# A change to a kernel

A Trainium2 kernel in raw Bass. Each change is traced through the code before it is run; then its result is given, and at the end why.

## The inputs

From the reference program:

~~~python
D_MODEL = 1024
BATCH = 1
SEQ = 1024
DEPTH = 1
DEC_BATCH = 1
DEC_SEQ = 64
PAST_LEN = 1024
CHUNK = 64
QUERY_BLOCK = 128
MIX_WIDTH = D_MODEL
RET_HEADS = 4
RET_HEAD_DIM = MIX_WIDTH // 2 // RET_HEADS
RET_WIDTH = RET_HEADS * RET_HEAD_DIM
RET_ROPE_THETA = 10000.0
ATT_HEADS = 8
ATT_HEAD_DIM = (MIX_WIDTH - RET_WIDTH) // ATT_HEADS
ATT_WIDTH = ATT_HEADS * ATT_HEAD_DIM
ATT_KV_HEADS = 2
ATT_ROT_DIM = ATT_HEAD_DIM // 4
ATT_ROPE_THETA = 500000.0
IDX_HEADS = 8
IDX_DIM = 64
IDX_ROT_DIM = IDX_DIM // 4
MAX_TOPK = 256
NORM_EPS = 1e-6
SPLIT_SIZES = (RET_WIDTH, RET_WIDTH, RET_WIDTH, RET_WIDTH,
               ATT_WIDTH, ATT_KV_HEADS * ATT_HEAD_DIM, ATT_KV_HEADS * ATT_HEAD_DIM, ATT_WIDTH,
               IDX_HEADS * IDX_DIM, IDX_DIM, IDX_HEADS)
D_IN = sum(SPLIT_SIZES)
SPLIT_POINTS = tuple(sum(SPLIT_SIZES[:i + 1]) for i in range(len(SPLIT_SIZES) - 1))
kernel_name = "hybrid_retention_dsa_stream_step"
_drawn_inputs = setup_inputs
def setup_inputs(seed: int = 0) -> dict:
    key = jax.random.key(seed)
    ks = jax.random.split(key, 11)
    f32 = jnp.float32
    return {
        'x_prompt': jax.random.normal(ks[0], (BATCH, SEQ, D_MODEL), f32),
        'x_sample': jax.random.normal(ks[1], (DEC_BATCH, DEC_SEQ, D_MODEL), f32),
        'state_ret': 0.05 * jax.random.normal(ks[2], (DEPTH, DEC_BATCH, RET_HEADS, RET_HEAD_DIM, RET_HEAD_DIM), f32),
        'cache_k': jax.random.normal(ks[3], (DEPTH, DEC_BATCH, PAST_LEN, ATT_KV_HEADS, ATT_HEAD_DIM), f32),
        'cache_v': jax.random.normal(ks[4], (DEPTH, DEC_BATCH, PAST_LEN, ATT_KV_HEADS, ATT_HEAD_DIM), f32),
        'cache_kidx': jax.random.normal(ks[5], (DEPTH, DEC_BATCH, PAST_LEN, IDX_DIM), f32),
        'norm_g': 1.0 + 0.05 * jax.random.normal(ks[6], (DEPTH, D_MODEL), f32),
        'w_in': jax.random.normal(ks[7], (DEPTH, D_MODEL, D_IN), f32) * (D_MODEL ** -0.5),
        'ret_gn_g': 1.0 + 0.05 * jax.random.normal(ks[8], (DEPTH, RET_WIDTH), f32),
        'w_out': jax.random.normal(ks[9], (DEPTH, MIX_WIDTH, D_MODEL), f32) * (MIX_WIDTH ** -0.5),
        'final_g': 1.0 + 0.05 * jax.random.normal(ks[10], (D_MODEL,), f32),
    }
def setup_inputs(seed=0):
    import zlib
    import numpy as np
    out = dict(_drawn_inputs(seed))
    spreads = {}
    factors = {'ret_gn_g': 3.006, 'cache_k': 2.672}
    for name, (base, spread) in spreads.items():
        noise = np.random.default_rng([zlib.crc32(name.encode()), seed]).standard_normal(out[name].shape)
        drawn = base * np.exp(spread * noise) if base else spread * noise
        out[name] = __import__('jax').numpy.asarray(drawn.astype(out[name].dtype))
    for name, factor in factors.items():
        out[name] = (out[name] * factor).astype(out[name].dtype)
    return out
~~~

## The kernel

This version passes the check below. Parts that the changes do not touch are left out, as marked.

~~~python
from contextlib import ExitStack
from math import erf, sqrt
import numpy as np
import concourse.bass as bass
from concourse import mybir
F32 = mybir.dt.float32
F32R = mybir.dt.float32r
BF16 = mybir.dt.bfloat16
ALU = mybir.AluOpType
ACT = mybir.ActivationFunctionType
AX_X = mybir.AxisListType.X
P = 128
D = 1024
KD = D // P
SEQ, DEC, PAST = 1024, 64, 1024
CHUNK = 64
NT = SEQ // P
TILES = NT + 1
SAMPLE = NT
RH, RD = 4, 128
AH, HD, KVH = 8, 64, 2
IH = 8
# ... lines 23 to 26 left out
BW = 512
# ... lines 28 to 56 left out
    order, last, exps = scores(0) + scores(1) + [("exp", 0, 0)], None, 1
# ... lines 58 to 99 left out
PRODUCTS = 3 * KD
# ... lines 101 to 103 left out
    before = done = AHEAD.get(t, 0)
# ... lines 105 to 129 left out
def constants():
# ... lines 131 to 145 left out
    first = (m < DEC) & (n < 2 * DEC)
# ... lines 147 to 171 left out
def hybrid_stream_step(nc, x_prompt, x_sample, state_ret, cache_k, cache_v, cache_kidx, norm_g, w_in,
# ... lines 173 to 184 left out
    k_out, v_out = (a.rearrange("t h d -> t (h d)") for a in (k_out, v_out))
    ks_out, vs_out, is_out = (a[0, 0] for a in (k_s, v_s, kidx_s))
# ... lines 187 to 193 stand in the diff
            size = int(np.prod(shape[1:])) * (2 if dt == BF16 else 4)
            where = place if at is None else at
            t = nc.alloc_sbuf_tensor_at(name, shape, dt, offset=where[0])
            where[0] += (size + 31) // 32 * 32
            return t
        SLOTS = 4
        where_slots, w_bytes = place[0], KD * BW * 4
        w_hi = [sb(f"w_hi{s}", [P, KD, BW], F32R) for s in range(SLOTS)]
        w_lo = [sb(f"w_lo{s}", [P, KD, BW], F32R) for s in range(SLOTS)]
        EARLY = 4
        at = [where_slots + (SLOTS - 1) * w_bytes]
        early = [sb(f"early{g}", [P, EARLY, BW], at=at) for g in range(2)]
        at = [where_slots + (2 * SLOTS - 1) * w_bytes]
# ... lines 207 to 214 left out
        rope_t = sb("rope_t", [P, TILES, 2 * ROT])
# ... lines 216 to 218 left out
        group_sq = sb("group_sq", [P, 4])
        rstd = sb("rstd", [P, 4])
# ... lines 221 to 229 stand in the diff
        kiT_hi, kiT_lo = (sb(f"kiT_{x}", [P, NK], F32R) for x in ("hi", "lo"))
        v_sb = sb("v_sb", [P, TILES, KVH * HD])
# ... lines 232 to 255 left out
        at = [phase_start]
        rq_row, rk_row, rv_row = (sb(f"{x}_row", [P, RH, RD], at=at) for x in ("rq", "rk", "rv"))
        rtmp = sb("rtmp", [P, RH, RD], at=at)
# ... lines 259 to 261 left out
        state = sb("state", [P, RH, RD], at=at)
        dec_t, start_t, dec_s = (sb(n, [P, RH, P], at=at) for n in ("dec_t", "start_t", "dec_s"))
        ro = sb("ro", [P, RH, RD], at=at)
        gn_t = sb("gn_t", [P, BW], at=at)
        rot_r = sb("rot_r", [P, 4, RD // 2], at=at)
        gate = sb("gate", [P, D], at=at)
# ... lines 268 to 275 stand in the diff
        bank = [ctx.enter_context(nc.psum_tensor(f"bank{b}", [P, BW], F32)) for b in range(NB)]
        filled = [ctx.enter_context(nc.semaphore(f"filled{b}")) for b in range(NB)]
        drained = [ctx.enter_context(nc.semaphore(f"drained{b}")) for b in range(NB)]
        def sem(name):
            return ctx.enter_context(nc.semaphore(name))
# ... lines 281 to 293 left out
        xn_ready = sem("xn_ready")
        xT_stored = sem("xT_stored")
# ... lines 296 to 301 stand in the diff
        q_roped = sem("q_roped")
        kv_roped = sem("kv_roped")
# ... lines 304 to 325 left out
        ro_stored = sem("ro_stored")
# ... lines 327 to 336 left out
        use = {}
        turn = [0]
        def take(key, b=None):
# ... lines 340 to 396 left out
        def of(key):
            return bank[bank_use(key)[0]]
        def wait_filled(eng, key):
            b, n = bank_use(key)
            eng.wait_ge(filled[b], n + 1)
        def wait_drained(eng, key):
            b, n = bank_use(key)
            eng.wait_ge(drained[b], n + 1)
        def wait_free(eng, key):
            b, n = bank_use(key)
            if not (isinstance(n, int) and n == 0):
                eng.wait_ge(drained[b], n)
        def fills(key):
            return filled[bank_use(key)[0]], 1
# ... lines 411 to 426 left out
        def hi_no(s, phase, t):
            if isinstance(t, int) and (s, phase, t) in hi_at:
                return hi_at[s, phase, t]
            return hi_o + int(s[-1]) + 2 * t + 1
# ... lines 431 to 454 left out
        def half_rows(a):
            return slice(a * HD, (a + 1) * HD)
# ... lines 457 to 468 left out
            return 1 + t if what == "y" else t
        def power_no(what, t):
# ... lines 471 to 476 stand in the diff
        def slot_items(slot, what):
            return [(slot, what, k) for k in range(KD)]
        items = (slot_items(0, "iq") + slot_items(1, "kv") + slot_items(2, "aq") + slot_items(3, "rq")
                 + [(None, "ci", b) for b in range(2)]
                 + slot_items(0, "rk") + slot_items(2, "rv") + slot_items(1, "rg")
                 + slot_items(3, "ag") + slot_items(0, "wo0") + slot_items(2, "wo1"))
        COLS = {"iq": [(C_IQ, 0, BW)], "kv": [(C_IK, 0, HD), (C_AK, HD, 2 * KVH * HD), (C_IW, HD + 2 * KVH * HD, IH)],
# ... lines 484 to 490 left out
        def staged_at(i):
            slot, w, _ = items[i]
# ... lines 493 to 500 left out
        for slot, w, k in items:
# ... lines 502 to 506 left out
        SLOT = {w: slot for slot, w, _ in items}
        WIDTH = {w: sum(c[2] for c in COLS[w]) for w in COLS}
# ... lines 509 to 516 left out
        def _(sp):
            def load(i):
                slot, w, k = items[i]
# ... lines 520 to 530 left out
                else:
                    rows = wo_rows if w.startswith("wo") else w_rows
                    for src, dst, n in COLS[w]:
                        sp.dma_start(buf[:, dst:dst + n], rows[:, k, src:src + n]).then_inc(done, 16)
            def load_early(w):
                for k in range(0, KD, EARLY):
# ... lines 537 to 543 left out
                    if i >= 4 * EARLY:
                        _, w2, k2 = items[i - 3 * EARLY - 1]
                        sp.wait_ge(w_split, split_no[w2, k2])
# ... lines 547 to 549 left out
            def load_x(t):
                wait_filled(sp, ("x1", "A", t - 1))
                for half in range(2):
                    src = xs if t == SAMPLE else xp[t * P + half * DEC:t * P + (half + 1) * DEC, :]
                    sp.dma_start(xin[half * DEC:(half + 1) * DEC, :], src).then_inc(x_in, 16)
            def load_cached_keys(g):
                wait_filled(sp, ("turn_ck", 0, 1) if g else ("x1", "A", SAMPLE))
                for to in range(2):
                    sp.dma_start(xin[:].rearrange("p (b a d) -> p b a d", a=2, d=HD)[:, :, to, :],
# ... lines 559 to 565 stand in the diff
                    if isinstance(t, int) and (phase, t) == ("R", 0):
                        if half == 0:
                            wait_filled(sp, ("aq", "A", SAMPLE))
                            sp.wait_ge(xT_stored, 16 * TILES)
                    elif half == 0:
                        sp.wait_ge(xT_half_used, spill_no(phase, t))
                    elif isinstance(t, int) and (phase, t) == ("O", 1):
# ... lines 573 to 584 stand in the diff
                    sp.wait_ge(y_stored, 32 * t)
                for half in range(2):
                    src = xp[bass.ds(t * P + half * DEC, DEC), :]
                    sp.dma_start(y_row[half * DEC:(half + 1) * DEC, :], src).then_inc(y_in, 16)
            def load_y_sample():
                sp.wait_ge(mixed_ready, 2 * TILES)
                for half in range(2):
                    sp.dma_start(gate[half * DEC:(half + 1) * DEC, :], xs).then_inc(y_last_in, 16)
# ... lines 593 to 636 left out
        def _(pe):
            def turn_x(t):
                pe.wait_ge(xn_ready, t + 1)
                for half in range(2):
                    key = (f"x{half}", "A", t)
                    wait_free(pe, key)
                    for j in range(4):
                        k = 4 * half + j
                        mm = pe.transpose(of(key)[:, j * P:(j + 1) * P], xin[:, k * P:(k + 1) * P], ident[:])
                    mm.then_inc(*fills(key))
            def product(key, slot, width, hi, lo, w=None, part=(0, PRODUCTS), x=None, last=False):
                if part[0] == 0:
                    wait_free(pe, key)
                out = of(key)[:, 0:width]
                for i in range(*part):
                    k, which = i // 3, i % 3
                    if x and which == 0 and k % 4 == 0:
                        if x[0] == "first":
                            pe.wait_ge(xT_0_in, 16)
                        elif x[0] == "spill":
                            pe.wait_ge(xT_in[k // 4], 16 * (x[1] + 1))
                        else:
                            wait_drained(pe, (f"{x[0]}{k // 4}", *x[1:]))
                    if w and which == 0:
                        pe.wait_ge(w_split, split_no[w, k])
                    mm = pe.matmul(out, (lo if which == 2 else hi)[:, k, :],
                                   (w_lo if which == 1 else w_hi)[slot][:, k, 0:width],
                                   start=(i == 0), stop=(i == PRODUCTS - 1))
                    if last and i == PRODUCTS // 2 - 1:
# ... lines 666 to 673 stand in the diff
                for j in range(n):
                    mm = pe.transpose(of(key)[:, j * P:(j + 1) * P], rows[:, j * P:(j + 1) * P], ident[:])
                mm.then_inc(*fills(key))
            def turn_heads(key, row, heads):
                wait_free(pe, key)
                for j, h in enumerate(heads):
                    mm = pe.transpose(of(key)[:, j * P:(j + 1) * P], row[:, h].rearrange("p a d -> p (a d)"), ident[:])
                mm.then_inc(*fills(key))
# ... lines 682 to 739 left out
            def attend(t):
# ... lines 741 to 743 left out
                for kind, h, n in attention_order(t):
# ... lines 745 to 765 left out
                    else:
# ... lines 767 to 771 left out
                        for j, (blk, rows) in enumerate(groups_of(t)[n]):
                            last = blk == len([1 for g in groups_of(t) for _ in g]) - 1
                            mm = pe.matmul(of(("attended", t))[:, h * HD:(h + 1) * HD],
# ... lines 775 to 798 left out
            def retain(t, st, ahead, first=False):
# ... lines 800 to 808 left out
                for h in range(RH):
                    mm = pe.matmul(of(key)[:, h * P:(h + 1) * P], rkT[:, h, :], rqT[:, h, :], start=True, stop=True)
# ... lines 811 to 815 left out
                for h in range(RH):
                    mm = pe.matmul(of(key)[:, h * RD:(h + 1) * RD], kd_row[:, h, :], rv_row[:, h, :],
                                   start=True, stop=True)
                mm.then_inc(*fills(key))
# ... lines 820 to 825 left out
                else:
                    wait_drained(pe, ("kv", "R", t - 1))
                wait_drained(pe, ("scores", "R", t))
                key = ("out", "R", t)
                wait_free(pe, key)
                for h in range(RH):
                    out = of(key)[:, h * RD:(h + 1) * RD]
                    pe.matmul(out, rqdT[:, h, :], st[:, h, :], start=True, stop=False)
                    mm = pe.matmul(out, rsT[:, h, :], rv_row[:, h, :], start=False, stop=True)
# ... lines 835 to 840 stand in the diff
                retain(t, state, (lambda: project_r("q", t + 1), lambda: project_r("k", t + 1),
                                  lambda: project_r("v", t + 1)), first)
# ... lines 843 to 857 stand in the diff
            retain(SAMPLE, state_s, (lambda: gate_r(0, True), lambda: None, lambda: gate_a(0, True)))
            def turn_mixed(t):
                for half in range(2):
                    pe.wait_ge(mixed_ready, 2 * t + half + 1)
                    turn_rows((f"turn{half}", "O", t), mixed[:, half * BW:(half + 1) * BW], 4)
            def out_tile(t, first=False, gates=True, t_last=False):
                if gates:
                    gate_r(t + 1)
# ... lines 866 to 871 stand in the diff
                        turn_mixed(SAMPLE)
            out_tile(0, first=True)
            with pe.Fori(1, NT - 1) as t:
                out_tile(t)
            out_tile(NT - 1, t_last=True)
            out_tile(SAMPLE, gates=False)
        @block.scalar
        def _(act):
# ... lines 880 to 889 left out
            def hi(key, dst, src=None):
                wait_filled(act, key)
                act.copy(dst, of(key)[:] if src is None else src).then_inc(hi_ready, 1)
# ... lines 893 to 895 left out
            def square_x(t):
                act.wait_ge(x_in, 32 * (t + 1))
                act.activation(probs[1][:, 0:D], xin[:], ACT.Square, accum_out=x_sq[:, 0:1]).then_inc(x_squared, 1)
# ... lines 899 to 904 left out
            def hi_cached_keys(g):
                for half in range(2):
                    key = ("turn_ck", g, half)
                    wait_filled(act, key)
                    ins = act.copy(kT_hi[:, g, half * BW:(half + 1) * BW], of(key)[:])
                ins.then_inc(hi_ready, 1)
            def hi_x(t):
# ... lines 912 to 918 stand in the diff
                elif name == "aq":
                    key = ("aq", "A", t)
# ... lines 921 to 923 left out
                    act.copy(aq_row[:].rearrange("p h d -> p (h d)"), of(key)[:]).then_inc(*drains(key))
                elif name == "iq":
# ... lines 926 to 929 left out
                    act.copy(q_row[:].rearrange("p h d -> p (h d)"), of(key)[:]).then_inc(*drains(key))
                elif name == "kv":
# ... lines 932 to 937 left out
                    act.copy(iw_row[:], of(key)[:, 5 * HD:KVW]).then_inc(rowed, 1)
# ... lines 939 to 957 left out
            def attend(t):
                for kind, h, g in copy_order(t):
# ... lines 960 to 967 left out
                    elif kind == "turn":
# ... lines 969 to 974 left out
                        if full:
                            ins = act.copy(pT[n % 2][:, 0:len(full), :],
# ... lines 977 to 1008 left out
            for t in range(TILES):
# ... lines 1010 to 1022 left out
                if searched(t):
                    n = keys_of(t)
                    if t == SAMPLE:
                        for c, (a, b) in enumerate(chunks_of(t)):
                            wait_filled(act, ("fold", c))
                            act.copy(idx[:, a:b], of(("fold", c))[:, 0:b - a]).then_inc(*drains(("fold", c)))
# ... lines 1029 to 1042 left out
                if t + 2 < TILES:
                    square_x(t + 2)
                if 2 <= t <= 5:
# ... lines 1046 to 1051 stand in the diff
                if not (isinstance(t, int) and t == 0):
                    wait_filled(act, ("out", "R", t - 1))
                act.copy(rv_row[:].rearrange("p h d -> p (h d)"), of(key)[:]).then_inc(*drains(key))
            def turned(t):
                key = ("turn_q", "R", t)
                wait_filled(act, key)
                act.copy(rqT[:].rearrange("p h d -> p (h d)"), of(key)[:]).then_inc(*drains(key))
                key = ("turn_k", "R", t)
                wait_filled(act, key)
                act.copy(rkT[:].rearrange("p h d -> p (h d)"), of(key)[:]).then_inc(*drains(key))
            def square(t):
                key = ("out", "R", t)
                wait_filled(act, key)
                if not (isinstance(t, int) and t == 0):
                    act.wait_ge(ro_stored, 16 * t)
                for h in range(RH):
                    ins = act.activation(ro[:, h, :], of(key)[:, h * RD:(h + 1) * RD], ACT.Square,
                                         accum_out=group_sq[:, h:h + 1])
                ins.then_inc(squared, 1)
# ... lines 1071 to 1078 left out
            for k in range(6, KD):
                round_w("rg", k)
            with act.Fori(1, NT - 1) as t:
                turned(t)
# ... lines 1083 to 1091 stand in the diff
            turned(SAMPLE)
            for k in range(6, KD):
                round_w("ag", k)
            for k in range(4):
                round_w("wo0", k)
            def gates(t):
                for half, name in enumerate(("rg", "ag")):
                    key = (name, "O", t)
                    wait_filled(act, key)
                    if not (isinstance(t, int) and t == 0):
                        act.wait_ge(mixed_ready, 2 * t - 1 + half)
                    act.activation(gate[:, half * BW:(half + 1) * BW], of(key)[:], ACT.Silu)\
# ... lines 1104 to 1110 stand in the diff
                round_w("wo0", k)
            hi_mixed(0)
# ... lines 1113 to 1123 stand in the diff
                i = item_no[w, k]
                dve.wait_ge(w_rounded, split_no[w, k])
                g = ones8 if w.startswith("wo") else g_in
                dve.scalar_tensor_tensor(
                    out=w_lo[SLOT[w]][:, k, 0:WIDTH[w]], in0=raw(i)[:, 0:WIDTH[w]],
# ... lines 1129 to 1133 left out
            def mean_square(no):
# ... lines 1135 to 1138 left out
                dve.scalar_tensor_tensor(out=mean2[:], in0=parts[:, :, 2], scalar=4.0 / D, in1=mean2[:],
                                         op0=ALU.mult, op1=ALU.add).then_inc(stat_done, 1)
                dve.wait_ge(stat_done, STAT * no + 3)
                dve.tensor_reduce(mean_sq[:, 0:1], mean2[:], AX_X, ALU.add).then_inc(stat_done, 1)
# ... lines 1143 to 1153 left out
            def lo(key, hi_index, dst, hi, src=None):
                dve.wait_ge(hi_ready, hi_index)
                dve.tensor_tensor(dst, of(key)[:] if src is None else src, hi.bitcast(F32), ALU.subtract)\
                   .then_inc(*drains(key))
            def lo_queries(name, t, dst):
                key = (name, "A", t)
                for a in range(2):
                    dve.wait_ge(hi_ready, hi_no(f"{name}{a}", "A", t))
                    ins = dve.tensor_tensor(packed(t, dst, a, half_rows(1 - a)), turned_heads(t, key, a),
                                            packed(t, dst, a, half_rows(a)).bitcast(F32), ALU.subtract)
                ins.then_inc(*drains(key))
# ... lines 1165 to 1167 left out
            def lo_cached_keys(g):
                dve.wait_ge(hi_ready, hi_no(f"ck{g}", "A", SAMPLE))
                for half in range(2):
                    c = slice(half * BW, (half + 1) * BW)
                    key = ("turn_ck", g, half)
                    dve.tensor_tensor(kT_lo[:, g, c], of(key)[:], kT_hi[:, g, c].bitcast(F32), ALU.subtract)\
                       .then_inc(*drains(key))
# ... lines 1175 to 1182 stand in the diff
                ins.then_inc(topk_step, 1)
                dve.wait_ge(topk_step, steps[0])
            def add_index(t):
                dve.wait_ge(kv_roped, t + 1)
                for kind, h, c in index_order(t):
# ... lines 1188 to 1194 left out
                    if h == 0:
                        ins = dve.tensor_scalar(idx[:, a:b], of(key)[:, 0:b - a], iw_s[:, 0:1], None, ALU.mult)
                    else:
                        wait_drained(dve, ("index", h - 1, c, t))
                        ins = dve.scalar_tensor_tensor(out=idx[:, a:b], in0=of(key)[:, 0:b - a],
# ... lines 1200 to 1337 left out
            for t in range(TILES):
# ... lines 1339 to 1341 left out
                else:
                    between("turn", 1)
                    choose(0)
                lo_queries("turn_aq", t, aqT)
                if 2 <= t <= 5:
                    for k in range(2 * t - 4, 2 * t - 2):
# ... lines 1348 to 1356 stand in the diff
                dve.tensor_tensor(row[:].rearrange("p h (a d) -> p (h a) d", a=2),
                                  of(key)[:].rearrange("p (g d) -> p g d", d=half), both, ALU.mult)
                tm = rtmp[:].rearrange("p h (a d) -> p h a d", a=2)
                ro_ = row[:].rearrange("p h (a d) -> p h a d", a=2)
                for a in range(2):
                    ins = dve.tensor_tensor(tm[:, :, a, :], x[:, :, 1 - a, :], sin.broadcast_to([P, RH, half]), ALU.mult)
                ins.then_inc(*drains(key))
                wait_drained(dve, key)
                dve.tensor_tensor(ro_[:, :, 0, :], ro_[:, :, 0, :], tm[:, :, 0, :], ALU.subtract)
                dve.tensor_tensor(ro_[:, :, 1, :], ro_[:, :, 1, :], tm[:, :, 1, :], ALU.add).then_inc(ready, 1)
            def rotate_q(t):
                dve.wait_ge(rot_in, 16 * (t + 1))
                if not (isinstance(t, int) and t == 0):
                    wait_filled(dve, ("turn_q", "R", t - 1))
                    dve.wait_ge(rk_ready, t)
                rotate(t, "q", rq_row, 0, rq_ready)
            def rotate_k(t):
                if not (isinstance(t, int) and t == 0):
                    wait_filled(dve, ("turn_k", "R", t - 1))
# ... lines 1376 to 1385 left out
            def retain(t, st, length):
# ... lines 1387 to 1389 left out
                for h in range(RH):
                    ins = dve.scalar_tensor_tensor(out=st[:, h, :], in0=st[:, h, :],
# ... lines 1392 to 1398 left out
                for h in range(RH):
                    ins = dve.scalar_tensor_tensor(out=ro[:, h, :], in0=of(key)[:, h * RD:(h + 1) * RD],
# ... lines 1401 to 1403 left out
            def retain_tile(t):
                rotate_q(t + 1)
                decay_scores(t, dec_t)
                rotate_k(t + 1)
                retain(t, state, P)
# ... lines 1409 to 1424 left out
            with dve.Fori(1, NT - 1) as t:
                retain_tile(t)
            rotate_q(SAMPLE)
            decay_scores(NT - 1, dec_t)
            rotate_k(SAMPLE)
# ... lines 1430 to 1435 stand in the diff
            for k in range(6, KD):
                split_w("ag", k)
            for k in range(4):
                split_w("wo0", k)
            retain(SAMPLE, state_s, DEC)
            def mix(t):
                dve.wait_ge(mix_in, 32 * (t + 1))
                for half_, name in enumerate(("rg", "ag")):
                    s = slice(half_ * BW, (half_ + 1) * BW)
                    wait_drained(dve, (name, "O", t))
                    dve.tensor_tensor(mixed[:, s], mixed[:, s], gate[:, s], ALU.mult).then_inc(mixed_ready, 1)
# ... lines 1447 to 1454 stand in the diff
                else:
                    dve.wait_ge(y_in, 32 * (t + 1))
                for half_ in range(2):
                    s = slice(half_ * BW, (half_ + 1) * BW)
                    key = (f"y{half_}", "O", t)
# ... lines 1460 to 1465 stand in the diff
                dve.wait_ge(rstd_ready, power_no("y", t) + 1)
                for half_ in range(2):
                    s = slice(half_ * BW, (half_ + 1) * BW)
                    dve.scalar_tensor_tensor(out=row[:, s], in0=row[:, s], scalar=rstd[:, 0:1], in1=fg_t[:, s],
# ... lines 1470 to 1479 left out
            for k in range(KD):
                split_w("wo1", k)
            mix(1)
            output(0)
# ... lines 1484 to 1489 stand in the diff
            output(SAMPLE, gate)
        @block.gpsimd
        def _(pool):
# ... lines 1493 to 1499 left out
            def step(ins):
                steps[0] += 1
                ins.then_inc(rope_step, 1)
                pool.wait_ge(rope_step, steps[0])
            def rotate(rows, heads, t):
# ... lines 1505 to 1509 left out
                for s in range(2):
                    sin = rope_t[:, t, ROT + s * h2:ROT + (s + 1) * h2].unsqueeze(1).broadcast_to([P, heads, h2])
                    ins = pool.tensor_tensor(b[:, :, s * h2:(s + 1) * h2], x[:, :, (1 - s) * h2:(2 - s) * h2], sin,
# ... lines 1513 to 1528 left out
            def rotate_kv(t):
                pool.wait_ge(rowed, t + 1)
                ins = rotate(kv_row[:].rearrange("p h a d -> p (h a) d"), 2 * (1 + KVH), t)
# ... lines 1532 to 1535 left out
                if t == SAMPLE:
                    w = iw_row[:].rearrange("p (j a) -> p a j", a=2)
                    for a in range(2):
                        r = slice(a * DEC, (a + 1) * DEC)
                        ins = pool.tensor_scalar(iw_s[r, 0:IH // 2], w[r, a, :], scale, None, ALU.mult)
                else:
                    ins = pool.tensor_scalar(iw_s[:], iw_row[:], scale, None, ALU.mult)
# ... lines 1543 to 1546 left out
                rows = slice(t * P, t * P + n) if t != SAMPLE else slice(0, DEC)
# ... lines 1548 to 1569 left out
            def store_attended(t):
# ... lines 1571 to 1574 left out
                for copy in range(2):
                    rows = att_mem[t * P + copy * DEC:t * P + (copy + 1) * DEC, :]
# ... lines 1577 to 1609 left out
            for dst, src in ((dec_t, decay), (start_t, from_start)):
                pool.dma_start(dst[:].rearrange("p h n -> p (h n)"), src).then_inc(r_early_in, 16)
            wait_drained(pool, ("turn_aq", "A", SAMPLE))
            pool.dma_start(fg_t[:], fg_row.broadcast_to([P, D])).then_inc(fg_in, 16)
# ... lines 1614 to 1618 left out
            def decay_rows(t, col):
                pool.wait_ge(rk_ready, t + 1)
                if not (isinstance(t, int) and t == 0):
                    wait_filled(pool, ("kv", "R", t - 1))
                pool.tensor_tensor(kd_row[:], rk_row[:], cst[:, col:col + RH].unsqueeze(2).broadcast_to([P, RH, RD]),
                                   ALU.mult).then_inc(kd_ready, 1)
            def decay_queries(t):
                wait_drained(pool, ("turn_q", "R", t))
                if not (isinstance(t, int) and t == 0):
                    wait_filled(pool, ("out", "R", t - 1))
                pool.tensor_tensor(rqdT[:], rqT[:], start_t[:], ALU.mult).then_inc(rqd_ready, 1)
            def store_ro(t):
                wait_drained(pool, ("out", "R", t))
                pool.dma_start(ret_mem[bass.ds(t * P, P), :], ro[:].rearrange("p h d -> p (h d)"))\
                    .then_inc(ro_stored, 16)
            def retain_tile(t):
                decay_queries(t)
                decay_rows(t + 1, 0)
                load_angles(t + 2)
                power(power_no("retained", t), 4)
                store_ro(t)
# ... lines 1640 to 1649 left out
            wait_drained(pool, ("kv", "R", NT - 1))
            pool.dma_start(ret_p[0, 0].rearrange("h d e -> d h e"), state[:]).then_inc(state_stored, 16)
            decay_queries(SAMPLE)
            def load_mix(t):
                rows = bass.ds(t * P, P)
                pool.dma_start(mixed[:, 0:BW], ret_mem[rows, :]).then_inc(mix_in, 16)
                pool.dma_start(mixed[:, BW:D], att_mem[rows, :]).then_inc(mix_in, 16)
            def finish(t, more=True):
                if more:
                    wait_filled(pool, ("turn1", "O", t))
                    load_mix(t + 1)
                power(power_no("y", t), 1)
                for half in range(2):
                    s = slice(half * BW, (half + 1) * BW)
                    pool.wait_ge(y_ready, 2 * t + half + 1)
                    if isinstance(t, int) and t == SAMPLE:
                        pool.dma_start(y_sample[0, :, s], gate[0:DEC, s]).then_inc(y_stored, 16)
                    else:
                        pool.dma_start(y_prompt[0, bass.ds(t * P, P), s], y_row[:, s]).then_inc(y_stored, 16)
            pool.wait_ge(ro_stored, 16 * NT)
            load_mix(0)
            power(power_no("retained", SAMPLE), 4)
            store_ro(SAMPLE)
            wait_drained(pool, ("kv", "R", SAMPLE))
            pool.dma_start(ret_s[0, 0].rearrange("h d e -> d h e"), state_s[:]).then_inc(state_stored, 16)
            finish(0)
            with pool.Fori(1, NT - 1) as t:
                finish(t)
            pool.wait_ge(ro_stored, 16 * TILES)
            finish(NT - 1)
            finish(SAMPLE, more=False)
            pool.wait_ge(y_stored, 32 * TILES)
            pool.wait_ge(state_stored, 32)
            pool.wait_ge(kv_stored, 48 * TILES)
_INS = ["x_prompt", "x_sample", "state_ret", "cache_k", "cache_v", "cache_kidx", "norm_g", "w_in", "ret_gn_g",
        "w_out", "final_g"]
_OUTS = [(1, SEQ, D), (1, DEC, D), (1, 1, RH, RD, RD), (1, 1, SEQ, KVH, HD), (1, 1, SEQ, KVH, HD), (1, 1, SEQ, HD),
# ... lines 1687 to 1702 left out
~~~

## The check

Each version is built for the chip and then run in the instruction-level simulator with its race detector on. The run must end, and the outputs must be finite and agree with the reference within bounds. A version can fail by a data race, a semaphore race, a deadlock, NaN or inf, wrong values, a read of memory that it has not written, or a refusal by the build. The simulator fills memory that was never written with NaN and refuses most reads of bytes that still belong to an earlier tile.

## Change 1, to the kernel above

~~~diff
--- before.py
+++ after.py
@@ -187,7 +187,7 @@
     ks_out, vs_out = (a.rearrange("t h d -> t (h d)") for a in (ks_out, vs_out))
     att_mem = nc.dram_tensor("attended", (TILES * P, BW), F32).ap()
     ret_mem = nc.dram_tensor("retained", (TILES * P, BW), F32).ap()
-    xT_mem = nc.dram_tensor("turned_x", (TILES * P, 2, D), F32).ap()
+    xT_mem = nc.dram_tensor("turned_x", (TILES * P, 2 * D), F32).ap()
     with ExitStack() as ctx:
         place = [(nc.sbuf_base + 63) // 32 * 32]
         def sb(name, shape, dt=F32, at=None):
@@ -221,9 +221,9 @@
         x_sq = sb("x_sq", [P, 2])
         x_rstd = sb("x_rstd", [P, 1])
         xin = sb("xin", [P, D])
-        xT = sb("xT", [P, 2, KD, P], F32R)
-        xT_hi, xT_lo = xT[:, 0], xT[:, 1]
-        xT_raw = xT[:].bitcast(F32).rearrange("p a k n -> p a (k n)")
+        xT = sb("xT", [P, KD, 2, P], F32R)
+        xT_hi, xT_lo = xT[:, :, 0, :], xT[:, :, 1, :]
+        xT_raw = xT[:].bitcast(F32).rearrange("p k a n -> p (k a n)")
         phase_start = place[0]
         NK = PAST + DEC
         kT_hi, kT_lo = (sb(f"kT_{x}", [P, KVH, NK], F32R) for x in ("hi", "lo"))
@@ -268,8 +268,9 @@
         mixed = sb("mixed", [P, D], at=at)
         fg_t = sb("fg_t", [P, D], at=at)
         at_x = list(at)
-        mT_hi, mT_lo = (sb(f"mT_{x}", [P, KD, P], F32R, at=at) for x in ("hi", "lo"))
-        xT_0 = sb("xT_0", [P, 2, KD, P], F32R, at=at_x)
+        mT = sb("mT", [P, KD, 2, P], F32R, at=at)
+        mT_hi, mT_lo = mT[:, :, 0, :], mT[:, :, 1, :]
+        xT_0 = sb("xT_0", [P, KD, 2, P], F32R, at=at_x)
         y_row = sb("y_row", [P, D], at=at)
         state_s = sb("state_s", [P, RH, RD], at=at)
         assert at[0] <= nc.sbuf_usable_end, at[0]
@@ -296,6 +297,8 @@
         xT_in = [sem(f"xT_in{half}") for half in range(2)]
         xT_half_used = sem("xT_half_used")
         xT_0_in = sem("xT_0_in")
+        swapped = sem("swapped")
+        united = sem("united")
         hi_ready = sem("hi_ready")
         rowed = sem("rowed")
         rope_step = sem("rope_step")
@@ -471,6 +474,8 @@
             return {"A": 0, "retained": 1, "y": 1 + TILES}[what] + t
         def spill_no(phase, t):
             return t + (TILES - 1 if phase == "O" else 0)
+        united_no = {key: n + 1 for n, key in enumerate(
+            [(name, "R", SAMPLE) for name in "qkv"] + [(name, "O", SAMPLE) for name in ("rg", "ag", "y0", "y1")])}
         R_EARLY = 16 * 2
         R_CONSTS = 16 * 3
         AO_STORES = 16 * (NT + 4)
@@ -559,7 +564,7 @@
                                  kc[:, :, g * HD:(g + 1) * HD]).then_inc(ck_in, 16)
             def store_turned(t):
                 wait_drained(sp, ("x1", "A", t))
-                sp.dma_start(xT_mem[t * P:(t + 1) * P, :, :], xT_raw)\
+                sp.dma_start(xT_mem[t * P:(t + 1) * P, :], xT_raw)\
                   .then_inc(xT_stored, 16)
             def load_turned(phase, t):
                 for half in range(2):
@@ -573,12 +578,11 @@
                         wait_filled(sp, ("v", "R", SAMPLE))
                     else:
                         wait_filled(sp, ("v" if phase == "R" else "ag", phase, t - 1))
-                    s = slice(half * BW, (half + 1) * BW)
-                    sp.dma_start(xT_raw[:, :, s],
-                                 xT_mem[bass.ds(t * P, P), :, s]).then_inc(xT_in[half], 16)
+                    s = slice(half * D, (half + 1) * D)
+                    sp.dma_start(xT_raw[:, s], xT_mem[bass.ds(t * P, P), s]).then_inc(xT_in[half], 16)
             def load_first_gated():
                 sp.wait_ge(ao_stored, AO_STORES)
-                sp.dma_start(xT_0[:].bitcast(F32).rearrange("p a k n -> p a (k n)"), xT_mem[0:P, :, :])\
+                sp.dma_start(xT_0[:].bitcast(F32).rearrange("p k a n -> p (k a n)"), xT_mem[0:P, :])\
                   .then_inc(xT_0_in, 16)
             def load_y(t):
                 if not (isinstance(t, int) and t == 0):
@@ -666,8 +670,23 @@
                         mm.then_inc(xT_half_used, 1)
                 if part[1] == PRODUCTS:
                     mm.then_inc(*fills(key))
+            def product_sample(key, slot, rows, x=None, last=False):
+                wait_free(pe, key)
+                for k in range(KD):
+                    if x and k % 4 == 0:
+                        if x[0] == "spill":
+                            pe.wait_ge(xT_in[k // 4], 16 * (x[1] + 1))
+                        else:
+                            wait_drained(pe, (f"{x[0]}{k // 4}", *x[1:]))
+                    both = rows[:, k].rearrange("p a n -> p (a n)")[:, DEC:DEC + P]
+                    for which, w in enumerate((w_hi, w_lo)):
+                        mm = pe.matmul(of(key)[:], both, w[slot][:, k, :], start=(k == 0 and which == 0),
+                                       stop=(k == KD - 1 and which == 1))
+                    if last and k == KD // 2 - 1:
+                        mm.then_inc(xT_half_used, 1)
+                mm.then_inc(*fills(key))
             def project(name, w, phase, t, first, part=(0, PRODUCTS), x=None, last=False, of_x=xT):
-                product((name, phase, t), SLOT[w], WIDTH[w], of_x[:, 0], of_x[:, 1], w if first else None, part, x,
+                product((name, phase, t), SLOT[w], WIDTH[w], of_x[:, :, 0, :], of_x[:, :, 1, :], w if first else None, part, x,
                         last)
             def turn_rows(key, rows, n):
                 wait_free(pe, key)
@@ -835,6 +854,10 @@
                 mm.then_inc(*fills(key))
                 ahead[2]()
             def project_r(name, t, first=False):
+                if isinstance(t, int) and t == SAMPLE:
+                    product_sample((name, "R", t), SLOT[f"r{name}"], xT,
+                                   ("spill", spill_no("R", t)) if name == "q" else None, name == "v")
+                    return
                 project(name, f"r{name}", "R", t, first, x=("spill", spill_no("R", t)) if name == "q" else None,
                         last=(name == "v"))
             def retain_tile(t, first=False):
@@ -843,15 +866,20 @@
             for name in "qkv":
                 project_r(name, 0, True)
             retain_tile(0, True)
-            with pe.Fori(1, NT) as t:
+            with pe.Fori(1, NT - 1) as t:
                 retain_tile(t)
+            retain_tile(NT - 1)
             def gate_r(t, first=False):
-                if first:
+                if isinstance(t, int) and t == SAMPLE:
+                    product_sample(("rg", "O", t), SLOT["rg"], xT, ("spill", spill_no("O", t)))
+                elif first:
                     project("rg", "rg", "O", t, True, x=("first",), of_x=xT_0)
                 else:
                     project("rg", "rg", "O", t, False, x=("spill", spill_no("O", t)))
             def gate_a(t, first=False):
-                if first:
+                if isinstance(t, int) and t == SAMPLE:
+                    product_sample(("ag", "O", t), SLOT["ag"], xT)
+                elif first:
                     project("ag", "ag", "O", t, True, of_x=xT_0)
                 else:
                     project("ag", "ag", "O", t, False, last=True)
@@ -866,6 +894,10 @@
                     turn_mixed(t)
                     gate_a(t + 1)
                 for half in range(2):
+                    if not gates:
+                        product_sample((f"y{half}", "O", t), SLOT[f"wo{half}"], mT,
+                                       ("turn", "O", t) if half == 0 else None)
+                        continue
                     product((f"y{half}", "O", t), SLOT[f"wo{half}"], BW, mT_hi, mT_lo,
                             f"wo{half}" if first else None, x=("turn", "O", t) if half == 0 else None)
                     if t_last and half == 0:
@@ -912,7 +944,8 @@
                 if t:
                     act.wait_ge(xT_stored, 16 * t)
                 for half in range(2):
-                    hi((f"x{half}", "A", t), xT_hi[:, 4 * half:4 * half + 4, :].rearrange("p k n -> p (k n)"))
+                    key = (f"x{half}", "A", t)
+                    hi(key, xT_hi[:, 4 * half:4 * half + 4, :], of(key)[:].rearrange("p (k n) -> p k n", n=P))
             def between(name, t):
                 if name == "x":
                     hi_x(t)
@@ -1046,6 +1079,13 @@
                     for k in range(2 * t - 4, 2 * t - 2):
                         round_w("rq", k)
             attend(SAMPLE)
+            def swap(key, dst, tops=(0, 1)):
+                wait_filled(act, key)
+                if united_no[key] > 1:
+                    act.wait_ge(united, united_no[key] - 1)
+                for a in tops:
+                    ins = act.copy(dst[half_rows(a), :], of(key)[half_rows(1 - a), :])
+                ins.then_inc(swapped, 1)
             def retained(t):
                 key = ("v", "R", t)
                 wait_filled(act, key)
@@ -1083,9 +1123,13 @@
                 square(t)
                 retained(t + 1)
             turned(NT - 1)
+            swap(("q", "R", SAMPLE), gate[:, 0:BW])
             for k in range(3):
                 round_w("ag", k)
+            swap(("k", "R", SAMPLE), gate[:, 0:BW])
             square(NT - 1)
+            swap(("v", "R", SAMPLE), gate[:, 0:BW])
+            act.wait_ge(united, united_no["v", "R", SAMPLE])
             retained(SAMPLE)
             for k in range(3, 6):
                 round_w("ag", k)
@@ -1104,7 +1148,8 @@
                        .then_inc(*drains(key))
             def hi_mixed(t):
                 for half in range(2):
-                    hi((f"turn{half}", "O", t), mT_hi[:, 4 * half:4 * half + 4, :].rearrange("p k n -> p (k n)"))
+                    key = (f"turn{half}", "O", t)
+                    hi(key, mT_hi[:, 4 * half:4 * half + 4, :], of(key)[:].rearrange("p (k n) -> p k n", n=P))
             square(SAMPLE)
             gates(0)
             for k in range(4, KD):
@@ -1113,11 +1158,18 @@
             for k in range(KD):
                 round_w("wo1", k)
             gates(1)
-            with act.Fori(1, NT) as t:
+            with act.Fori(1, NT - 1) as t:
                 hi_mixed(t)
                 gates(t + 1)
+            hi_mixed(NT - 1)
+            for name in ("rg", "ag"):
+                swap((name, "O", SAMPLE), rtmp[:].rearrange("p h d -> p (h d)"))
+            act.wait_ge(united, united_no["ag", "O", SAMPLE])
+            gates(SAMPLE)
             wait_filled(act, ("y1", "O", NT - 1))
             hi_mixed(SAMPLE)
+            for half in range(2):
+                swap((f"y{half}", "O", SAMPLE), (rq_row, rk_row)[half][:].rearrange("p h d -> p (h d)"), (0,))
         @block.vector
         def _(dve):
             def split_w(w, k):
@@ -1175,8 +1227,9 @@
             def lo_x(t):
                 for half in range(2):
                     s = slice(4 * half, 4 * half + 4)
-                    lo((f"x{half}", "A", t), hi_no(f"x{half}", "A", t),
-                       xT_lo[:, s, :].rearrange("p k n -> p (k n)"), xT_hi[:, s, :].rearrange("p k n -> p (k n)"))
+                    key = (f"x{half}", "A", t)
+                    lo(key, hi_no(f"x{half}", "A", t), xT_lo[:, s, :], xT_hi[:, s, :],
+                       of(key)[:].rearrange("p (k n) -> p k n", n=P))
             steps = [0]
             def step(ins):
                 steps[0] += 1
@@ -1348,9 +1401,15 @@
                         split_w("rq", k)
             attend(SAMPLE)
             half = RD // 2
+            def unite(key, part):
+                dve.wait_ge(swapped, united_no[key])
+                dve.tensor_tensor(of(key)[:], of(key)[:], part, ALU.add).then_inc(united, 1)
+                dve.wait_ge(united, united_no[key])
             def rotate(t, name, row, table, ready):
                 key = (name, "R", t)
                 wait_filled(dve, key)
+                if isinstance(t, int) and t == SAMPLE:
+                    unite(key, gate[:, 0:BW])
                 sin = rot_r[:, table + 1, :].unsqueeze(1)
                 x = of(key)[:].rearrange("p (h a d) -> p h a d", a=2, d=half)
                 both = rot_r[:, table, :].unsqueeze(1).broadcast_to([P, 2 * RH, half])
@@ -1430,6 +1489,7 @@
             for k in range(3):
                 split_w("ag", k)
             retain(NT - 1, state, P)
+            unite(("v", "R", SAMPLE), gate[:, 0:BW])
             for k in range(3, 6):
                 split_w("ag", k)
             decay_scores(SAMPLE, dec_s)
@@ -1447,8 +1507,9 @@
             def lo_mixed(t):
                 for half_ in range(2):
                     s = slice(4 * half_, 4 * half_ + 4)
-                    lo((f"turn{half_}", "O", t), hi_no(f"turn{half_}", "O", t),
-                       mT_lo[:, s, :].rearrange("p k n -> p (k n)"), mT_hi[:, s, :].rearrange("p k n -> p (k n)"))
+                    key = (f"turn{half_}", "O", t)
+                    lo(key, hi_no(f"turn{half_}", "O", t), mT_lo[:, s, :], mT_hi[:, s, :],
+                       of(key)[:].rearrange("p (k n) -> p k n", n=P))
             def output(t, row=y_row):
                 if row is gate:
                     dve.wait_ge(y_last_in, 32)
@@ -1460,6 +1521,12 @@
                     wait_filled(dve, key)
                     dve.tensor_tensor(row[:, s], of(key)[:], row[:, s], ALU.add).then_inc(*drains(key))
                     wait_drained(dve, key)
+                    if row is gate:
+                        dve.wait_ge(swapped, united_no[key])
+                        dve.tensor_tensor(row[0:DEC, s], row[0:DEC, s],
+                                          (rq_row, rk_row)[half_][0:DEC].rearrange("p h d -> p (h d)"), ALU.add)\
+                           .then_inc(united, 1)
+                        dve.wait_ge(united, united_no[key])
                     ins = half_stats(row, half_)
                 ins.then_inc(stat_done, 1)
                 mean_square(stat_no("y", t))
@@ -1484,6 +1551,8 @@
             with dve.Fori(1, NT - 1) as t:
                 out_tile(t)
             lo_mixed(NT - 1)
+            for name in ("rg", "ag"):
+                unite((name, "O", SAMPLE), rtmp[:].rearrange("p h d -> p (h d)"))
             mix(SAMPLE)
             lo_mixed(SAMPLE)
             output(NT - 1)
~~~

### Trace

1. The diff, hunk by hunk.
   - `xT_mem` becomes (TILES*P, 2*D), and `xT` becomes [P, KD, 2, P]. `mT` and `xT_0` take the same layout.
   - Semaphores `swapped` and `united` are added, with the table `united_no`.
   - `store_turned`, `load_turned` and `load_first_gated` are flattened.
   - `product_sample` serves q, k, v, rg, ag, y0 and y1 of SAMPLE. PE's R loop loses trip NT-1, which is peeled.
   - `hi_x`, `hi_mixed`, `lo_x` and `lo_mixed` use three-dimensional views.
   - ACT gains `swap` (scratch `gate`, `rtmp`, `rq_row`, `rk_row`), and its O loop is peeled.
   - DVE gains `unite`, and a second add in `output`.

2. Layout. Row k of a partition holds hi in 128 columns and lo in the next 128. Half 0 of the load is columns 0:1024, which is k 0..3 with 256 each. Half 1 is k 4..7. `pe.wait_ge(xT_in[k // 4], ...)` matches this split. The store writes 2048 floats per row, and `xT_0` reads 2048. `mT` takes 8 KiB, as the two old tensors did, so `at` ends where it did.

3. Operands of the sample product. `[:, DEC:DEC + P]` covers columns 64..191: hi of tokens 64..127, then lo of tokens 0..63. `load_x` puts `xs` in both halves, so each 64-column group is the same 64 tokens. Output rows 0..63 are hi·(w_hi+w_lo) and rows 64..127 are lo·(w_hi+w_lo). Their sum is the projection plus the lo·lo term, which is more precise than before. The output is 512 fp32, one bank. `start` is set once, at k=0 with w_hi, and accumulation follows on all quadrants.

4. The swap. For a=0, dst rows 0:64 take bank rows 64:128, and the reverse for a=1. The starts are 0 and 64. `unite` then adds bank and part, leaving the full value in both halves. It has one PSUM input and an fp32 PSUM output, which respects the PSUM page's limit of one PSUM tensor input and 4-byte writes.

5. Counts. `united_no` is q 1, k 2, v 3, rg 4, ag 5, y0 6, y1 7. ACT swaps in exactly that order and DVE unites in that order. Each swap waits for united at number-1, so `gate` and `rtmp` are not overwritten before DVE has read them. `dve.wait_ge(swapped, n)` can be met only by the nth increment, since ACT is the only incrementer.

6. Could the R tail deadlock? ACT runs turned(7), swap q, ag 0..2, swap k, square(7), swap v. DVE runs rotate_q(8), decay_scores(7), rotate_k(8), split ag 0..2, retain(7), unite v.
   - swap q needs q(8) filled, which rotate_q already needed.
   - swap k needs united 1, met in rotate_q, and k(8) filled. Where PE projects k lies partly in left-out lines, but DVE's rotate_k already preceded retain(7), so k(8) could not depend on that drain.
   - ag 0..2 are rounded before swap k, while DVE splits them after rotate_k. No cycle.
   - retain(7) needs squared, which comes from square(7) before swap v.
   - v(8) follows out(7) on PE, and its fill needs neither swap k nor swap v.

   The chain runs through.

7. Scratch lifetimes. `gates(0)` writes `gate` after ACT waits for united 3, so DVE's read is done. `load_y_sample` writes it after mixed_ready 18, past gates(SAMPLE). What shared `gate`'s bytes in phase A is in left-out lines and is not guessed at. `rtmp` was last read by rotate_k(SAMPLE), before united 3. `rq_row` was read by turn_q(SAMPLE), which ACT waited on in `turned(SAMPLE)`. `rk_row`'s readers come before the retained output that the mixed tile needs.

8. Spill counting. xT_half_used gets nine increments from v(0..8); the sample one is at k=3 with w_lo, the last matmul to touch half 0. Loading O tile 1 waits for spill_no = 9. Tile 8 waits for 16 = 9 + ag(1..7). The sample ag no longer increments, and no printed load waits for 17. Half 1 waits for the `ag` or `v` fill, which is kept.

9. Peeled loops. PE has trips 1..6 and then 7 with an integer, so `t + 1 == SAMPLE` takes the new branch. ACT's O loop has trips 1..6, then hi_mixed(7), swaps, gates(8). DVE has lo_mixed(7), unite rg, unite ag, mix(8). swap rg needs rg(8), filled at the head of out_tile(7). swap ag needs united 4, and gate_a(8) follows turn_mixed(7). gates(SAMPLE) waits for united 5 before reading the banks.

10. The retained rows of the second half. mT's hi columns are tokens 64..127 of the mixed tile, so rows 64..127 must now equal rows 0..63. Before, only `gate[0:DEC]` reached the output. The attended half stores `for copy in range(2)`, so it is duplicated. The retained half depends on `dec_s` and `start_t`. The printed `first = (m < DEC) & (n < 2 * DEC)` lets keys of the first copy serve queries of both copies, which points to a valid second half. `start_t` for n ≥ 64 may carry an extra power of 64 steps. The per-head norm would cancel that if `dec_s` carries it too. The deciding lines are left out, so this remains an open risk of wrong values.

11. The y banks. DVE does `wait_filled(dve, key)` and reads the whole bank. ACT's `swap` for y0 waits for filled and united ≥ 5, long met. For y1 it waits for united 6, met before DVE's half_stats and y1 read. Does anything order ACT's read against DVE's first read? Nothing printed does. Both are reads, and the bank is never refilled, so no data are changed under either. The PSUM page warns that two engines reading one bank × quadrant at once collide on hardware. Whether the check counts two reads is not shown. For y0, DVE is likely still in output(7); for y1, half_stats separates the starts somewhat.

12. The second add. `row[0:DEC]` and the `rq_row` slice both start at partition 0. The row was written before `wait_drained(dve, key)`, and `dve.wait_ge(united, ...)` precedes `half_stats`. Rows 64..127 of `gate` are finite and not stored.

13. Weighing. Counts, layouts and peeled loops close. Two risks remain: the unordered pair of reads on the y1 bank (a conflict only if reads count), and the unseen second half of `dec_s`. The riskiest new access is the reuse of `gate` as scratch, closed by `act.wait_ge(united, united_no["v", "R", SAMPLE])`. The forecast is a narrow pass, with the bank conflict the likeliest failure.

Verdict before the run: it passes the check (chance of passing: 56 in 100).

### Result

The version failed with a data race.

~~~text
PsumBankConflict: PSUM bank conflict (core 0): Activation READ(bank7) and the earlier DVE READ(bank7) both use PSUM bank 7, partitions 64-95, and nothing orders them: the earlier instruction is DVE instruction #1129 and engine Activation is only synchronized with DVE instructions through #1119.
Prior Instruction I-7590 : DVE TensorTensor wait:S[filled7]>=35 out=[dt.float32@gate_120_set:[[1024, 128], [1, 512]]] in=[dt.float32@bank7_set:[[512, 128], [1, 512]], dt.float32@gate_120_set:[[1024, 128], [1, 512]]] op=AluOpType.add  update:S[drained7]++1
Current Instruction I-5419 : ACT TensorCopy wait:S[united]>=5 out=[dt.float32@rq_row_104_set:[[512, 64], [1, 512]]] in=[dt.float32@bank7_set+32768:[[512, 64], [1, 512]]]  update:S[swapped]++1
~~~

## Trying a fix

Step 11 found this. Bank 7 holds `y0` of SAMPLE: the DVE add (I-7590, `filled7` >= 35) and ACT's `swap` into `rq_row` (I-5419, `united` >= 5) are its two unordered reads. `swap` must wait for that add's `drained7` increment; `y1` needs the same.

~~~diff
--- before.py
+++ after.py
@@ -1170,4 +1170,5 @@
             hi_mixed(SAMPLE)
             for half in range(2):
+                wait_drained(act, (f"y{half}", "O", SAMPLE))
                 swap((f"y{half}", "O", SAMPLE), (rq_row, rk_row)[half][:].rearrange("p h d -> p (h d)"), (0,))
         @block.vector
~~~

DVE increments `drained` with its first add, before it waits on `swapped`, so ACT's new wait closes no cycle and orders both y reads. The other `unite` calls wait for `swapped` before touching their banks. No count or space changes. The remaining risk is wrong values in rows 64 to 127 of the retained output, which step 10 left open and which rests on left-out lines for `dec_s` and `start_t`. Chance of passing: 72 in 100.

The patched version gave wrong values.

~~~text
output 0 (1, 1024, 1024): relative error 2.071e-06 (under 2e-2 is asked for); farthest at (0, 790, 330): 0.06404754519462585 for 0.06401292234659195
output 1 (1, 64, 1024): relative error 2.777e-02 (under 2e-2 is asked for); farthest at (0, 0, 315): 0.32808318734169006 for 0.5531164407730103
output 2 (1, 1, 4, 128, 128): relative error 6.992e-06 (under 2e-2 is asked for); farthest at (0, 0, 3, 66, 47): 0.4009874761104584 for 0.401170939207077
output 3 (1, 1, 1024, 2, 64): relative error 3.932e-07 (under 2e-2 is asked for); farthest at (0, 0, 601, 1, 29): -3.3073861598968506 for -3.3073830604553223
output 4 (1, 1, 1024, 2, 64): relative error 3.911e-07 (under 2e-2 is asked for); farthest at (0, 0, 617, 0, 47): -4.245337963104248 for -4.2453413009643555
[cut]
~~~

### A second try, on top of the first

The first fault is gone: the bank conflict no longer shows, and a value fault that it hid does. Only output 1, the sample's y, is reported wrong before the message is cut; it is farthest off at row 0. In `product_sample`, `[:, DEC:DEC + P]` takes the hi part from rows 64 to 127 of `mixed`, and the lo part from rows 0 to 63. The attended half is stored twice by `for copy in range(2)`, but `store_ro` stores rows 64 to 127 of `ro` as computed. Step 10 left open whether those match; likely `dec_s` or `start_t` scales them differently, so that the norm does not restore them. With `product_sample` kept for y, a repair must supply equal halves. Storing `ro[0:DEC]` twice does so whatever the tables hold; `ro_stored` then ends 16 higher.

~~~diff
--- before.py
+++ after.py
@@ -1740,5 +1740,8 @@
             load_mix(0)
             power(power_no("retained", SAMPLE), 4)
-            store_ro(SAMPLE)
+            wait_drained(pool, ("out", "R", SAMPLE))
+            for copy in range(2):
+                rows = ret_mem[SAMPLE * P + copy * DEC:SAMPLE * P + (copy + 1) * DEC, :]
+                pool.dma_start(rows, ro[0:DEC].rearrange("p h d -> p (h d)")).then_inc(ro_stored, 16)
             wait_drained(pool, ("kv", "R", SAMPLE))
             pool.dma_start(ret_s[0, 0].rearrange("h d e -> d h e"), state_s[:]).then_inc(state_stored, 16)
@@ -1746,5 +1749,5 @@
             with pool.Fori(1, NT - 1) as t:
                 finish(t)
-            pool.wait_ge(ro_stored, 16 * TILES)
+            pool.wait_ge(ro_stored, 16 * (TILES + 1))
             finish(NT - 1)
             finish(SAMPLE, more=False)
~~~

Both halves of `ret_mem`'s last tile now hold the rows that fed the output before the change, and the gates are united in both halves, so hi and lo come from equal rows. The wait for 160 counts both stores before `load_mix(SAMPLE)`. The risks are a left-out wait on `ro_stored`, and a sample attended half that is not duplicated as its store loop suggests. Chance of passing: 84 in 100.

The patched version passed the check.

The run confirms both patches together, with the first also free of the conflict in the run before; the patched version was not run on a chip. It cures both faults: ACT's copies can no longer overlap the first y adds, and the sample's retained rows go out in two stores instead of one. "`swap` must wait for that add's `drained7` increment" is too strong: DVE's add could wait for `swapped` instead. Naming `dec_s` or `start_t` was a guess at left-out lines; the run tests only the unequal halves.

## Why change 1 failed

The rule comes from the message and the PSUM page: two engines on one bank and quadrant must be ordered, reads against reads included. Before the change DVE alone read the sample's y banks. On a chip the fault would do harm whenever the reads overlap: the page gives `PSUM_COLLISION` and mostly wrong data for colliding reads. How often they overlap here is not run.

The second fault has its own rule: rows that a product pairs as hi and lo must hold equal values. Earlier only `gate[0:DEC]` reached the output.

The trace in hindsight. Step 11 found the exact pair and then let it go: "Both are reads, and the bank is never refilled, so no data are changed under either." That looked only at stored bytes. The PSUM page, which the step cites, counts reads against reads as collisions, so "Whether the check counts two reads is not shown" should have been settled as a fault. "DVE is likely still in output(7)" is timing, not order. Step 13 carried only y1 forward, although step 11 had already noted that the wait for y0 was "long met". Step 13 also called the reuse of `gate` the riskiest new access; its own wait closed that one, and the unordered bank reads were the fault.

Step 10 also named the second fault and left it open, and step 13 kept it as a risk. The runs bear it out: y of the sample was wrong, and came right once `ro[0:DEC]` was stored to both halves. The step's reading that the printed `first` line "points to a valid second half" led the wrong way for the retained rows. Why rows 64 to 127 of `ro` differ rests on left-out lines. The patched version does not depend on those rows, which the trace could have asked for without seeing the tables.

To carry over. When a change lets a second engine read or write a PSUM bank, require that waits, direct or through other instructions, order the two engines' accesses to each shared quadrant; a common wait on the fill does not order them against each other, and two reads can collide as well. When it starts to use rows that earlier went unused, show that they hold the right values.
